# A change to a kernel

A Trainium2 kernel in raw Bass. Each change is traced through the code before it is run; then its result is given, and at the end why.

## The inputs

From the reference program:

~~~python
D_MODEL = 1024
BATCH = 1
SEQ = 512
DEPTH = 2
HEAD_DIM = 64
H_A = D_MODEL // HEAD_DIM
KV_A = 4
G_A = H_A // KV_A
WINDOW_A = 128
BLOCK_A = 128
H_B = D_MODEL // HEAD_DIM
DILATED_GROUPS = ((128, 1), (512, 4), (2048, 16))
N_GROUPS_B = len(DILATED_GROUPS)
BLOCK_B = 64
D_FF = -(-8 * D_MODEL // (3 * 256)) * 256
RMS_EPS = 1e-6
NEG = -1e30
DEPTH_2 = 1
CTX_LEN = 256
GRID_W = 64
H_M = 8
D_HM = 64
W_M = H_M * D_HM
H_R = 8
D_HR = 64
W_R = H_R * D_HR
MIX_W = W_M + W_R
W_LORA = 64
A_LORA = 64
G_LORA = 128
CONV_K = 3
CONV_CH = 2 * W_M + 3 * W_R
SECTION_WIDTHS = (W_M, W_M, W_R, W_R, W_R, W_M, W_M, 4 * H_M, W_LORA, W_LORA, A_LORA, G_LORA)
IN_COLS = sum(SECTION_WIDTHS)
SPLIT_POINTS = tuple(int(v) for v in np.cumsum(SECTION_WIDTHS)[:-1])
CHUNK = 64
N_GROUPS = 4
E_PER_GROUP = 8
N_EXPERTS = N_GROUPS * E_PER_GROUP
TOP_K_IN_GROUP = 2
D_EXPERT = 512
MOE_BLOCK = 256
ALPHA = (2.0 * DEPTH_2) ** 0.25
BETA = (8.0 * DEPTH_2) ** -0.25
DECAY_SCALE = math.exp(-0.5)
def setup_inputs(seed=0):
    out = dict(first_inputs(seed))
    for name, value in second_inputs(seed + 1).items():
        if name != "x":
            out[name + "_2"] = value
    return out
def setup_inputs(seed=0):
    import zlib
    import numpy as np
    out = dict(_drawn_inputs(seed))
    spreads = {}
    factors = {'norm_mix': 3.337,
     'sink_a': 21.344,
     'ctx_2': 3.955,
     'c_ctx_2': 3.542,
     'm_bias_i_2': 14.157,
     'm_bias_f_2': 2.698,
     'm_norm_w_2': 4.641,
     'r_kk_2': 138.409,
     'r_ka_2': 3.158,
     'r_norm_w_2': 4.119,
     'r_norm_b_2': 19.394,
     'ln2_b_2': 2.823,
     'rt_g_b_2': 19.681,
     'rt_e_b_2': 14.563}
    for name, (base, spread) in spreads.items():
        noise = np.random.default_rng([zlib.crc32(name.encode()), seed]).standard_normal(out[name].shape)
        drawn = base * np.exp(spread * noise) if base else spread * noise
        out[name] = jnp.asarray(drawn.astype(out[name].dtype))
    for name, factor in factors.items():
        out[name] = (out[name] * factor).astype(out[name].dtype)
    return out
~~~

## The kernel

This version passes the check below. Parts that the changes do not touch are left out, as marked.

~~~python
from contextlib import ExitStack
import numpy as np
import concourse.bass as bass
from concourse import mybir
F32 = mybir.dt.float32
F32R = mybir.dt.float32r
U32 = mybir.dt.uint32
ALU = mybir.AluOpType
ACT = mybir.ActivationFunctionType
AX = mybir.AxisListType
P = 128
D = 1024
DC = D // P
T = 512
TT = T // P
DH = 64
# ... lines 17 to 53 left out
    def end(self, units, ahead=0):
# ... lines 55 to 62 left out
    def feed(self, sp, units, ahead=RING, first=0):
# ... lines 64 to 69 left out
        whole = last // RING
# ... lines 71 to 79 left out
    whole = count // step if count // step >= least else 0
# ... lines 81 to 93 left out
    def semaphores(self, name, names):
        fresh = [self.nc.alloc_semaphore(f"{name}_{n}") for n in names]
        if self.retired:
            self.nc.clear_and_free_semaphores(self.retired)
        self.retired = fresh
        return fresh
# ... lines 100 to 179 left out
        def sb(n, shape, dt=F32):
            return ctx.enter_context(nc.sbuf_tensor(f"{name}_{n}", shape, dt))
        hidden = sb("hidden_hi", [P, FC, T], F32R), sb("hidden_lo", [P, FC, T], F32R)
        silu, whole = sb("silu", [P, 2, T]), sb("whole", [P, 2, T])
# ... lines 184 to 188 left out
        sq = Squares(c, x, squares_of, (squares, added_up))
        gate_done, silu_ready, whole_ready, hidden_hi_ready, hidden_ready, down_done, added = normed.use(rest)
        bank = c.bank
# ... lines 192 to 298 left out
        self.c, self.src, self.parts, self.rows, self.scale, self.shift, self.kept = c, src, parts, rows, scale, shift, kept
# ... lines 300 to 317 left out
    def center(self, dve):
        dve.wait_ge(self.summed, 1)
        dve.tensor_scalar(self.rows[:, 0, :], self.c.bank[7][:, 0:CTX], 1.0 / D, None, ALU.mult).then_inc(self.mean_ready, 1)
        dve.wait_ge(self.mean_ready, 1)
        for k in range(DC):
            dve.tensor_tensor(self.src[:, k, :], self.src[:, k, :], self.rows[:, 0, :], ALU.subtract).then_inc(self.centered, 1)
# ... lines 324 to 358 left out
        sq = Squares(c, x, ctx.enter_context(nc.sbuf_tensor(f"{name}_squares", [P, 2, T], F32)), (squared, added_up))
        bank = c.bank
# ... lines 361 to 440 left out
    bank = c.bank
# ... lines 442 to 445 left out
        chunk_done, copied, v_done, v_copied, scale_loaded, constants_loaded = normed.use(fresh)
# ... lines 447 to 533 left out
        def sb(n, shape):
            return ctx.enter_context(nc.sbuf_tensor(f"ada_{n}", shape, F32))
        self.c, self.w, self.cond, self.bias, self.mod, self.mod1 = c, w, cond, bias, mod, mod1
        self.n_out = 6 * DC
        self.groups = U_ADA // 2
        self.spread, self.pick, self.rows = sb("spread", [P, DC, ADA_WIDE]), sb("pick", [P, ADA_WIDE]), sb("rows", [P, self.n_out * P])
# ... lines 540 to 559 left out
        rows = self.rows[:, :].rearrange("p (m q i) -> p q m i", q=ADA_TILES, i=ADA_WIDE)
# ... lines 561 to 579 left out
def attention_stage(nc, c, w, items, name, sink, project=None, modulation=None):
    N = len(items)
# ... lines 582 to 586 left out
    with ExitStack() as ctx:
        def sb(n, shape):
            return ctx.enter_context(nc.sbuf_tensor(f"{name}_{n}", shape, F32))
# ... lines 590 to 602 left out
        pairs = project.pairs if project else 0
# ... lines 604 to 617 left out
        with nc.Block() as block:
# ... lines 619 to 746 left out
            def _(act):
# ... lines 748 to 751 left out
                for i in range(N + LAG):
                    if i < N:
                        it = items[i]
                        act.wait_ge(negtop_ready, i + 1)
                        for half in HALVES:
                            act.activation(prob[:, i % SB, half, 0:it.keys], prob[:, i % SB, half, 0:it.keys], ACT.Exp,
                                           bias=negtop[:, i, half:half + 1], accum_out=den[:, i, half:half + 1]).then_inc(prob_ready, 1)
# ... lines 759 to 781 left out
        rows = [slice(half * DH, (half + 1) * DH) for half in range(2)]
# ... lines 783 to 791 left out
def attention_b_items(qk, v, dist, o):
    items = []
    for m in range(DC):
        heads = [2 * m, 2 * m + 1]
        rows = [slice(half * DH, (half + 1) * DH) for half in range(2)]
        cols = [slice(h * DH, (h + 1) * DH) for h in heads]
# ... lines 798 to 808 left out
class ProjectB:
    chunks, pairs, units = 6, DC, U_QK_B * DC
    def __init__(self, c, h, qk, scale):
        self.c, self.h, self.qk, self.scale = c, h, qk, scale
    def copy(self, eng, w, pair, j, done, copied):
        n = pair * self.chunks + j
        if n % 2 == 0:
            eng.wait_ge(done, n // 2 + 1)
        else:
            eng.wait_ge(w.used, w.at + n // 2 + 1)
        src, dst, rstd = self.c.bank[7][:, :], self.qk[pair % 2][:, j, :], self.c.rstd[:, :]
        if j != 1:
            src, rstd = (v.rearrange("p (i r) -> p r i", r=4) for v in (src, rstd))
            dst = dst.rearrange("p (r i) -> p r i", r=4)
        if j % 2 == 0:
            eng.scalar_tensor_tensor(out=dst, in0=src, scalar=self.scale[:, pair:pair + 1], in1=rstd, op0=ALU.mult, op1=ALU.mult).then_inc(copied, 1)
        else:
            eng.tensor_tensor(dst, src, rstd, ALU.mult).then_inc(copied, 1)
def values_b_stage(nc, c, w, h, x, gain, v, dist, constants):
    with ExitStack() as ctx:
# ... lines 829 to 834 left out
        with nc.Block() as block:
# ... lines 836 to 870 left out
            def _(act):
# ... lines 872 to 875 left out
                for n in range(6):
# ... lines 877 to 882 left out
                    for t in range(2):
                        act.activation(v[:, n // 2, t, n % 2 * T:(n % 2 + 1) * T], c.bank[n % 2 * 4 + t][:, :], ACT.Copy,
                                       scale=columns(n, t)).then_inc(copied_act, 1)
# ... lines 886 to 897 left out
DM = 512
MC = DM // P
NH = 8
CTX = 256
TA = CTX + T
TAT = TA // P
# ... lines 904 to 906 left out
DECAY = float(np.exp(-0.5))
# ... lines 908 to 924 left out
        self.c, self.x, self.kept, self.h, self.scale, self.shift, self.pads, self.loads = c, x, kept, h, scale, shift, pads, loads
        self.z, self.sq = room[:, 0:DC, :], room[:, DC:DC + 2, :]
# ... lines 927 to 933 left out
        for to, of in self.loads:
# ... lines 935 to 999 left out
    def step(ins, wait=True):
# ... lines 1001 to 1007 left out
class Gates:
# ... lines 1009 to 1012 left out
        self.low, self.b, self.m, g.inter, self.reset = (buffer(n, i) for i, n in enumerate(("low", "bm", "m", "inter", "reset")))
        self.small = nc.alloc_sbuf_tensor_at("gates_small", [GR, 2, TAT], F32, offset=at + 4 * TA * 5)
        g.bm, g.rows = self.b, (self.low, self.reset, self.m)
    def use(self, semaphores):
        (self.dve_step, self.neg_ready, self.exp_ready, self.ln_ready, self.pre_ready, self.post_ready, self.turned, self.cleared) = semaphores
    def vector(self, dve):
        R = slice(0, GR)
        u, g, small = self.u, self.g, self.small
        low, m, b, reset = (x[R, :] for x in (self.low, self.m, self.b, self.reset))
        def tiles(x):
            return x.rearrange("p (j t) -> p j t", t=P)
# ... lines 1024 to 1047 left out
        for d in range(2):
            side = slice(SIDE[d], SIDE[d] + 8)
            end = 0 if d else P - 1
# ... lines 1051 to 1062 left out
        act.activation(b, b, ACT.Ln, bias=1.0).then_inc(self.ln_ready, 1)
# ... lines 1064 to 1074 left out
def project_in_stage(nc, c, w, h, u, pads, entry, gates, constants):
# ... lines 1076 to 1097 left out
    with nc.Block() as block:
# ... lines 1099 to 1114 left out
        def _(pe):
            entry.tensor(pe)
            for n, (kind, m) in enumerate(items):
# ... lines 1118 to 1123 left out
                wide = P // 2 if kind in ("la", "li", "lf") else P
# ... lines 1125 to 1188 left out
        def _(dve):
            entry.vector(dve)
            for m in range(CONV_CHUNKS):
# ... lines 1192 to 1196 left out
                def weight(dy, dx):
                    col = COLS["conv"] + (3 * dy + dx) * CONV_CHUNKS + m
# ... lines 1199 to 1224 left out
def gates_stage(nc, c, u, g, constants):
    cols_copied, spread, spread_copied, constants_loaded = c.semaphores("gates", ("cols_copied", "spread", "spread_copied", "constants_loaded"))
    with nc.Block() as block:
# ... lines 1228 to 1233 left out
        def _(pe):
            for d in range(2):
                for mm in range(MC):
# ... lines 1237 to 1240 left out
                    end = 0 if d else P - 1
# ... lines 1242 to 1254 left out
def mlstm_stage(nc, c, u, g, hsum):
    with ExitStack() as ctx:
        def sb(n, shape):
            return ctx.enter_context(nc.sbuf_tensor(f"ml_{n}", shape, F32))
# ... lines 1259 to 1273 left out
        with nc.Block() as block:
# ... lines 1275 to 1344 left out
            def _(dve):
# ... lines 1346 to 1360 left out
                def weigh(n):
                    for q in range(2):
                        i = first_of[n] + q
                        dve.wait_ge(exp_ready, i + 1)
# ... lines 1365 to 1371 left out
                for n, (d, p, t) in enumerate(steps):
                    following = shown[shown.index(n) + 1] if n in shown[:-1] else None
                    if p < TAT - 1:
# ... lines 1375 to 1378 left out
                        dve.tensor_tensor(kw[:, n % 2, :].rearrange("p (h e) -> p h e", e=DH),
                                          ktm[:, t, :].rearrange("p (h e) -> p h e", e=DH),
                                          wts.unsqueeze(2).broadcast_to([P, NH, DH]), ALU.mult).then_inc(kw_ready, 1)
# ... lines 1382 to 1388 left out
                    if t >= 2:
                        for q in range(2):
# ... lines 1391 to 1394 left out
                            dve.tensor_tensor(small[:, 0, i % 2, :], o[:, :, DH], g.cols[:, 2 * TAT + t, rows], ALU.max).then_inc(den_step, 1)
# ... lines 1396 to 1408 left out
                    if p < TAT - 1:
                        dve.wait_ge(gain_done, n + 1)
                        dve.tensor_tensor(state[:, d, :, :], state[:, d, :, :],
                                          g.decay[:, d, :, t:t + 1].broadcast_to([P, MC, DH + 1]), ALU.mult).then_inc(state_step, 1)
                        dve.wait_ge(state_step, 2 * n + 3)
                        dve.tensor_tensor(state[:, d, :, :], state[:, d, :, :],
# ... lines 1415 to 1428 stand in the diff
        small_at = c.ring_at + 4 * (RB * TAT * 4 * P + 3 * DM)
        edges = nc.alloc_sbuf_tensor_at("rp_edges", [P, 2, 2, MC, TAT], F32, offset=small_at)
        one_ka = nc.alloc_sbuf_tensor_at("rp_one_ka", [P, MC], F32, offset=small_at + 4 * 4 * MC * TAT)
        early = nc.alloc_sbuf_tensor_at("rp_early", [P, RB * TAT * 4 * P], F32, offset=c.ring_at)
        sq = early[:, 0:2 * TA].rearrange("p (i t) -> p i t", t=TA)
        rk = early[:, 2 * TA:2 * TA + 2 * T].rearrange("p (i t) -> p i t", t=T)
        grown = early[:, 2 * TA + 2 * T:2 * TA + 2 * T + MC * TA].rearrange("p (m t) -> p m t", t=TA)
# ... lines 1436 to 1458 stand in the diff
                for s in stored:
# ... lines 1460 to 1474 stand in the diff
                    else:
                        pe.wait_ge(padded, 1)
                    ms = slice(m * P, (m + 1) * P)
                    pe.matmul(c.wide[2][:, 0:T], lowrank[:, 1, ms], u.la[:, CTX:TA], start=True, stop=True)
                    pe.matmul(c.wide[2][:, T:TA], lowrank[:, 1, ms], u.la[:, 0:CTX], start=True, stop=True).then_inc(a_done, 1)
                def squares(m):
                    pe.wait_ge(sq_ready, m + 1)
                    rows = slice(32 * m, 32 * m + 32)
                    pe.matmul(c.wide[3][rows, 0:T], c.same[:, 48:80], sq[:, m % 2, CTX:TA], start=True, stop=True)
                    pe.matmul(c.wide[3][rows, T:TA], c.same[:, 48:80], sq[:, m % 2, 0:CTX], start=True, stop=True).then_inc(square_summed, 1)
                def spread_root(m):
                    pe.wait_ge(rn_ready, 1)
                    pe.wait_ge(heads_ready, 1)
                    if m >= 1:
                        pe.wait_ge(kh_ready, m)
                    pe.matmul(c.wide[3][:, 0:T], heads[:, m, :], rn[:, 0:T], start=True, stop=True)
                    pe.matmul(c.wide[3][:, T:TA], heads[:, m, :], rn[:, T:TA], start=True, stop=True).then_inc(spread, 1)
                def bonus(m):
                    pe.wait_ge(rk_ready, m + 1)
                    if m < 2:
                        pe.wait_ge(a_ready, MC)
                    else:
                        pe.wait_ge(bonus_ready, m - 1)
                    pe.matmul(c.bank[4 + m % 2][:, :], c.same[:, :], rk[:, m % 2, :], start=True, stop=True).then_inc(bonus_done, 1)
                def gate(m):
                    if m < 2:
                        pe.wait_ge(bonus_ready, m + 3)
                    else:
                        pe.wait_ge(g_ready, m - 1)
                    pe.matmul(c.bank[4 + m % 2][:, :], lowrank[:, 2, m * P:(m + 1) * P], u.lg[:, :], start=True, stop=True).then_inc(g_done, 1)
                def turn(t):
                    if t < 2:
                        pe.wait_ge(kh_ready, MC)
                    else:
                        pe.wait_ge(v_copied, t - 1)
# ... lines 1510 to 1582 stand in the diff
                        gate(2 * i - 2)
                        gate(2 * i - 1)
                    if i in (3, 4, 5):
                        values(2 * i - 6)
                        values(2 * i - 5)
                act.wait_ge(edge_ready, 2)
# ... lines 1589 to 1617 stand in the diff
                    dve.wait_ge(grown_ready, m + 1)
                    dve.tensor_tensor(r.kmod[:, m, :], grown[:, m, :], kk[:, m, :], ALU.mult).then_inc(kmod_ready, 1)
                    dve.wait_ge(kmod_ready, m + 1)
                    if m >= 2:
                        dve.wait_ge(bonus_done, m - 1)
                    dve.scalar_tensor_tensor(out=rk[:, m % 2, :], in0=rr[:, m, CTX:TA], scalar=col("r_bonus", m), in1=r.kmod[:, m, CTX:TA],
                                             op0=ALU.mult, op1=ALU.mult).then_inc(rk_ready, 1)
                def minus(m):
                    dve.wait_ge(kh_ready, m + 1)
                    dve.wait_ge(grown_ready, m + 1)
                    dve.scalar_tensor_tensor(out=r.a[:, m, :], in0=r.a[:, m, :], scalar=-1.0, in1=r.kh[:, m, :], op0=ALU.mult,
                                             op1=ALU.mult).then_inc(minus_ready, 1)
                def bonus(m):
                    dve.wait_ge(bonus_done, m + 1)
                    dve.tensor_tensor(r.bonus[:, m, :], c.bank[4 + m % 2][:, :], rv[:, m, CTX:TA], ALU.mult).then_inc(bonus_ready, 1)
                step = chain_of(dve, gain_step)
                def gain(d):
                    step(dve.tensor_tensor(f.gain[:, d, :, :], edges[:, d, 1, :, :], edges[:, d, 0, :, :], ALU.subtract))
                    pairs = list(zip(ORDER[d], ORDER[d][1:]))
                    for now, then in pairs:
                        add = dve.tensor_tensor(f.gain[:, d, :, now:now + 1], f.gain[:, d, :, now:now + 1], edges[:, d, 0, :, then:then + 1], ALU.add)
                        if (now, then) == pairs[-1]:
# ... lines 1640 to 1658 stand in the diff
                dve.reciprocal(rn[:, :], rn[:, :]).then_inc(rn_ready, 1)
                keys(0)
                norm(0)
# ... lines 1662 to 1672 left out
                bonus(2)
                minus(3)
                bonus(3)
# ... lines 1676 to 1696 stand in the diff
    with ExitStack() as ctx:
        def sb(n, shape, dt=F32):
            return ctx.enter_context(nc.sbuf_tensor(f"rw_{n}", shape, dt))
        both = range(2)
        G = [nc.alloc_sbuf_tensor_at("rw_G0", [P, 2, NH, 4 * P], F32, offset=room.ring_at), sb("G1", [P, 2, NH, 4 * P])]
        F = [nc.alloc_sbuf_tensor_at("rw_F0", [P, 2, MC, 4, P], F32, offset=room.x_at), sb("F1", [P, 2, MC, 4, P])]
# ... lines 1703 to 1705 left out
        tm = [sb(f"tm{d}", [P, 2, DM]) for d in both]
        base, U = [sb(f"base{d}", [P, NH, DH]) for d in both], [sb(f"U{d}", [P, NH, DH]) for d in both]
        baseT = [base[d][:, :, :].rearrange("p h e -> p (h e)").rearrange("p (m t) -> p m t", t=P) for d in both]
        S, S2 = [sb(f"S{d}", [P, MC, DH]) for d in both], [sb(f"S2{d}", [P, MC, DH]) for d in both]
        sq, st = base[0][:, :, :].rearrange("p h e -> p (h e)"), sb("st", [P, TT, 4, NH])
# ... lines 1711 to 1713 left out
        fresh = c.semaphores("rw", [f"{n}{d}" for n in names for d in both] + ["norm_step", "var_ready", "root_ready", "normed", "turned", "mixed", "masks_loaded",
# ... lines 1715 to 1719 left out
        norm_step, var_ready, root_ready, normed, turned, mixed_ready, masks_loaded, x_taken, rows_stored = fresh[2 * len(names):]
# ... lines 1721 to 1738 left out
        with nc.Block() as block:
            @block.sync
            def _(sp):
                for p in range(TAT):
# ... lines 1743 to 1746 left out
                    if p == 0:
                        for to, of in masks.loads:
                            sp.dma_start(to, of).then_inc(masks_loaded, 16)
                    if p == 2:
                        for to, of in stores:
                            sp.dma_start(to, of, allow_slow_non_contiguous=True).then_inc(rows_stored, 16)
                sp.wait_ge(rows_stored, 16 * len(stores))
            @block.gpsimd
            def _(pool):
                def fill(p, d):
# ... lines 1757 to 1759 left out
                    for y in (X, XT):
                        pool.tensor_copy(y[d][:, p % 2, :, :], masks.ident[:, :].unsqueeze(1).broadcast_to([P, NH, DH])).then_inc(filled[d], 1)
# ... lines 1762 to 1784 left out
            def _(pe):
# ... lines 1786 to 1797 left out
                def pairs(p, d, m):
# ... lines 1799 to 2128 left out
class HeadNorm:
    NAMES = ("hn_heads_ready", "hn_summed", "hn_centered", "hn_squared", "hn_square_summed", "hn_var_ready", "hn_root_ready", "hn_rstd_ready",
             "hn_gain_ready", "hn_spread", "hn_shift_ready", "hn_scaled", "hn_gained", "hn_mixed_ready", "x_back")
    def __init__(self, ctx, nc, c, mixed, g, bonus):
        self.c, self.g, self.bonus = c, g, bonus
        self.y = [mixed[:, MC + m, :] for m in range(MC)]
        self.sq, self.gain = (ctx.enter_context(nc.sbuf_tensor(f"hn_{n}", [P, MC, T], F32)) for n in ("sq", "gain"))
# ... lines 2136 to 2142 left out
    def col(self, name, m):
        return self.c.cols[:, COLS[name] + m:COLS[name] + m + 1]
# ... lines 2145 to 2218 left out
def route_stage(nc, c, w, o, x, kept, g, bonus, rows, hT, consts, loads, route, tokens):
    NR = E_GROUPS + EXPERTS
    rt, rt_bias, iota, earlier, pairs = consts
    with ExitStack() as ctx:
        def sb(n, shape, dt=F32):
            return ctx.enter_context(nc.sbuf_tensor(f"rt_{n}", shape, dt))
# ... lines 2225 to 2227 left out
        eg, sums, group = sb("eg", [P, TT, E_GROUPS]), sb("sums", [P, TT, 8]), sb("group", [P, TT])
        oh, pick, own = sb("oh", [P, TT, E_GROUPS]), sb("pick", [P, TT, E_GROUPS, E_EACH]), sb("own", [P, TT, E_EACH])
# ... lines 2230 to 2244 left out
        before, total = counts[:, 0:TT * EXPERTS], counts[:, TT * EXPERTS:]
        logits, SLOTS_AT = c.bank[2][:, 0:TT * NR], c.bank[1][:, 0:2 * P]
        TURN = c.wide[0], c.wide[2]
        with nc.Block() as block:
# ... lines 2249 to 2350 left out
            def _(dve):
# ... lines 2352 to 2354 left out
                for t in range(TT):
# ... lines 2356 to 2359 left out
                    for half in range(2):
                        cols = slice(half * T, (half + 1) * T)
# ... lines 2362 to 2420 left out
                def spread(v):
# ... lines 2422 to 2472 left out
        def sb(n, shape, dt=F32):
            return ctx.enter_context(nc.sbuf_tensor(f"ex_{n}", shape, dt))
        w_hi, w_lo = [sb(f"w_hi{i}", [P, UNIT], F32R) for i in range(RING)], [sb(f"w_lo{i}", [P, UNIT], F32R) for i in range(RING)]
        rows, results = route.tokens, sb("results", [P, 2, D])
# ... lines 2477 to 2681 left out
def tail_stage(nc, c, route, pair_rows, rows, rows_loaded, out):
    with ExitStack() as ctx:
        def sb(n, shape):
            return ctx.enter_context(nc.sbuf_tensor(f"tail_{n}", shape, F32))
        both, x = sb("both", [P, TT, 2, D]), route.normed
# ... lines 2687 to 2689 left out
        loaded, (grown, scaled, summed, gated, added, placed, stored) = fresh[:TT], fresh[TT:]
# ... lines 2691 to 2723 left out
def load_stage(nc, pairs, name):
    done = nc.alloc_semaphore(name)
# ... lines 2726 to 2733 left out
def second_block(nc, c, w, a, x, mod, mod1, ctx_parts, out, upto, dump):
    with ExitStack() as block_ctx:
        def sb(n, shape, dt=F32):
            return block_ctx.enter_context(nc.sbuf_tensor(n, shape, dt))
# ... lines 2738 to 2744 left out
        tokens, pair_rows = [nc.dram_tensor(n, shape, F32, kind="Internal").ap() for n, shape in (("tokens", [T, D]), ("pair_rows_out", [2 * T, D]))]
# ... lines 2746 to 2749 left out
        with ExitStack() as mixer_ctx:
            def sm(n, shape, dt=F32):
                return mixer_ctx.enter_context(nc.sbuf_tensor(n, shape, dt))
# ... lines 2753 to 2765 left out
            with ExitStack() as in_ctx:
                def si(n, shape, dt=F32):
                    return in_ctx.enter_context(nc.sbuf_tensor(n, shape, dt))
# ... lines 2769 to 2771 left out
                with ExitStack() as m_ctx:
                    def smm(n, shape, dt=F32):
                        return m_ctx.enter_context(nc.sbuf_tensor(n, shape, dt))
# ... lines 2775 to 2779 left out
                    with ExitStack() as p_ctx:
                        def sp_(n, shape, dt=F32):
                            return p_ctx.enter_context(nc.sbuf_tensor(n, shape, dt))
# ... lines 2783 to 2797 left out
                        r.lowrank = nc.alloc_sbuf_tensor_at("lowrank", [P, 3, DM], F32, offset=c.ring_at + 4 * 2 * TAT * 4 * P)
                        constants = [(u.pair[:, :, :], a["pair_rows"]), (u.never[:, :, :], a["never"])]
                        project_in_stage(nc, c, w, h_parts, u, pads, entry, gates, constants)
                    if upto == 6:
                        return dump(u.conv)
                    g.cols = smm("gate_cols", [P, 3 * TAT, GR])
                    g.sc = nc.alloc_sbuf_tensor_at("ml_sc", [P, 4, 4, P], F32, offset=c.ring_at)
                    g.hout = raw[:, 2 * DM:3 * DM].rearrange("p (i e t) -> p i e t", i=2, t=DH)
                    g.qi, g.decay = view(4096, 2 * MC, T).rearrange("p (d m) t -> p d m t", d=2), smm("decay", [P, 2, MC, TAT])
                    g.ktm = view(8192, TAT, DM)
                    g.kw, g.expo = view(2048, 2, DM), view(3072, 8, P).rearrange("p (i e) t -> p i e t", i=2)
                    gates_stage(nc, c, u, g, [(r.lowrank[:, :, :], a["lowrank"])])
                    mlstm_stage(nc, c, u, g, hsum)
# ... lines 2811 to 2817 stand in the diff
                masks.level = r_ctx.enter_context(nc.sbuf_tensor("level_mask", [P, 2, LEVELS - 1, DH], U32))
                masks.ident = r_ctx.enter_context(nc.sbuf_tensor("half_ident", [P, DH], F32))
                masks.loads = [(masks.ident[:, :], a["half_ident"]), (masks.level[:, :, :, :], a["level_mask"]), (masks.pair[:, :, :], a["pair_mask"])]
# ... lines 2821 to 2823 left out
            if upto == 8:
                return dump(mixed)
            rt, rt_bias = sm("rt", [P, DC, E_GROUPS + EXPERTS]), sm("rt_bias", [P, E_GROUPS + EXPERTS])
            iota, earlier, pairs = sm("iota", [P, P]), sm("earlier", [P, P]), sm("pairs", [P, 2, TT, 2])
# ... lines 2828 to 2834 left out
        rows, rows_loaded = Bag(), nc.alloc_semaphore("tail_rows_loaded")
        rows.gate, rows.scale, rows.shift = [sb(f"tail_row_{n}", [P, D])[:, :] for n in ("g2", "ln2_g", "ln2_b")]
# ... lines 2837 to 2842 left out
COLS = {}
def columns(names):
    at = 0
    for n, wide in names:
        COLS[n] = at
# ... lines 2848 to 2852 left out
def first_block(nc, c, w, a, x, mod, mod1, ctx_parts, upto, dump):
    with ExitStack() as first:
        h = tuple(first.enter_context(nc.sbuf_tensor(n, [P, DC, T], F32R)) for n in ("h_hi", "h_lo"))
        w.hi = [first.enter_context(nc.sbuf_tensor(f"unit_hi{i}", [P, UNIT], F32R)) for i in range(2)]
        c.rstd, c.squares = (first.enter_context(nc.sbuf_tensor(n, [P, T], F32)) for n in ("rstd", "squares"))
        c.rstd_columns = first.enter_context(nc.sbuf_tensor("rstd_columns", [P, 2, TT], F32))
        with ExitStack() as layer:
            def sl(n, shape):
                return layer.enter_context(nc.sbuf_tensor(n, shape, F32))
            q, k_, v, o = sl("q_a", [P, DC, T]), sl("k_a", [P, 2, T]), sl("v_a", [P, TT, 2 * P]), sl("o_a", [P, DC, T])
            dist, sink, scale = sl("dist_a", [P, 3 * P]), sl("sink", [P, HEADS]), sl("q_scale_a", [P, DC])
# ... lines 2864 to 2879 left out
        with ExitStack() as layer:
            def sl(n, shape, dt=F32):
                return layer.enter_context(nc.sbuf_tensor(n, shape, dt))
# ... lines 2883 to 2885 left out
            dist, scale = sl("dist_b", [P, TT, T + 2 * P], mybir.dt.bfloat16), sl("q_scale_b", [P, DC])
# ... lines 2887 to 2896 left out
def program(nc, a, out, upto=99, dump=None):
    with ExitStack() as ctx:
        def sb(n, shape, dt=F32):
            return ctx.enter_context(nc.sbuf_tensor(n, shape, dt))
# ... lines 2901 to 2907 left out
        c.wide = [ctx.enter_context(nc.psum_tensor(f"wide{i}", [P, 1024], F32)) for i in range(4)]
        c.bank = [c.wide[i // 2][:, i % 2 * 512:(i % 2 + 1) * 512] for i in range(8)]
        c.ident = sb("ident", [P, P])
        c.ones = sb("ones", [P, P])
        c.cols = sb("cols", [P, N_COLS])
        c.x_at = -(-nc.sbuf_base // 32) * 32
# ... lines 2914 to 2946 left out
def first_block_units(i):
    order = [m // 4 * 8 + m % 4 + 4 * half for m in range(DC) for half in range(2)]
# ... lines 2949 to 2961 left out
    for m in range(DC):
        cols = slice(m * P, (m + 1) * P)
# ... lines 2964 to 2967 left out
def second_block_units(i):
# ... lines 2969 to 2971 left out
    zeros = np.zeros((D, P), w_in.dtype)
# ... lines 2973 to 2983 left out
def distances():
# ... lines 2985 to 2988 left out
    own = np.abs(i - np.arange(P)[None, :])
# ... lines 2990 to 2995 left out
def query_scales():
    heads_a = [[m // 4 * 8 + m % 4 + 4 * half for half in range(2)] for m in range(DC)]
    heads_b = [[2 * m + half for half in range(2)] for m in range(DC)]
    return [np.repeat(np.array([[DH ** -0.5 / -slopes()[h] for h in hs] for hs in heads], np.float32).T, DH, 0) for heads in (heads_a, heads_b)]
def mixer_constants():
    pair = np.zeros((P, 8, P), np.float32)
    for d in range(2):
        for h in range(NH):
            pair[SIDE[d] + h, d * MC + h // 2, h % 2 * DH:h % 2 * DH + DH] = 1
    i = np.arange(P)
    same = (i[:, None] // DH == i[None, :] // DH).astype(np.float32)
    before = [i[:, None] < i[None, :], i[:, None] > i[None, :]]
    upto = [b | np.eye(P, dtype=bool) for b in before]
    never = np.stack([np.where(u_, 0, -1e30) for u_ in upto], 1).astype(np.float32)
# ... lines 3010 to 3015 stand in the diff
        high, low = i[:, None] >> k & 1, i[None, :] >> k & 1
        level[:, 0, k, :] = in_block & (high == 1) & (low == 0)
        level[:, 1, k, :] = in_block & (high == 0) & (low == 1)
    return {"pair_rows": pair, "same": same, "never": never, "pair_mask": pair_mask,
# ... lines 3020 to 3026 stand in the diff
    i = {k: np.asarray(v) for k, v in i.items()}
    dist_a, dist_b = distances()
    q_scale_a, q_scale_b = query_scales()
    of = lambda name: i[name + "_2"][0].reshape(-1)
    cols = [i["norm_mix"][0], i["norm_mix"][1], i["norm_ffn"][0], i["norm_ffn"][1], i["norm_final"], of("conv_w"), of("r_w0"),
            of("r_a0"), of("r_kk"), of("r_ka"), of("r_bonus"), of("m_norm_w"), of("r_norm_w"), of("r_norm_b")]
    gate_bias = np.zeros((64, 2), np.float32)
    for n, name in enumerate(("m_bias_i_2", "m_bias_f_2")):
        gate_bias[0:NH, n], gate_bias[32:32 + NH, n] = i[name][0]
    lowrank = np.zeros((P, 3, DM), np.float32)
# ... lines 3037 to 3042 stand in the diff
        "ctx": feature_major(i["ctx_2"][0]),
        "cond": np.ascontiguousarray(np.stack([feature_columns(i["c_2"][0]), feature_columns(i["c_ctx_2"])], 2)),
        "ada_b": np.ascontiguousarray(feature_columns(i["b_ada_2"][0])),
        "cols": np.ascontiguousarray(np.concatenate([feature_columns(v) for v in cols], 1)),
        "gate_bias": gate_bias,
        "lowrank": lowrank,
        "rt": np.ascontiguousarray(rt.reshape(DC, P, -1).transpose(1, 0, 2)),
        "rt_bias": np.concatenate([i["rt_g_b_2"][0], i["rt_e_b_2"][0]]),
        "ln_rows": np.stack([i[name + "_2"][0] for name in ("ln1_g", "ln1_b", "ln2_g", "ln2_b")]),
        "ident": np.eye(P, dtype=np.float32),
        "dist_a": dist_a,
        "dist_b": dist_b,
# ... lines 3055 to 3061 stand in the diff
    from concourse.bass_utils import run_bass_kernel_spmd
    nc = bacc.Bacc("TRN2", target_bir_lowering=False, num_devices=1)
    arrays = {"in_" + k: v for k, v in arrays_of(inputs).items()}
# ... lines 3065 to 3068 left out
    return np.ascontiguousarray(result.transpose(1, 0, 2).reshape(T, D))[None]
~~~

## The check

Each version is built for the chip and then run in the instruction-level simulator with its race detector on. The run must end, and the outputs must be finite and agree with the reference within bounds. A version can fail by a data race, a semaphore race, a deadlock, NaN or inf, wrong values, a read of memory that it has not written, or a refusal by the build. The simulator fills memory that was never written with NaN and refuses most reads of bytes that still belong to an earlier tile. The race detector takes semaphore waits and drains, with what follows from them, as order. Queue order serves between TensorE's matmuls and transposes, except in the row-tile case below; on another engine it does not order a compute instruction's write after an earlier compute instruction's read, whatever the distance. It also counts as data races, when nothing orders them, two engines on one PSUM bank and 32-partition quadrant, reads included; two matmuls from different row tiles of one tiling mode into one bank and quadrant; and two Pool instructions in which different Q7 cores both read or both write the same 16 partitions, the cores being counted from each operand's start partition. A wait on an engine's compute instruction covers its earlier compute instructions. Most reads of SBUF or PSUM bytes last written under another tensor's name are refused, padding included.

## Change 1, to the kernel above

~~~diff
--- before.py
+++ after.py
@@ -1415,14 +1415,13 @@
                                           GAIN[n % 2][:, 0:MC * (DH + 1)].rearrange("p (m e) -> p m e", e=DH + 1),
                                           ALU.add).then_inc(state_step, 1)
 LEVELS = 7
-def rwkv_prepare_stage(nc, c, u, r, f):
+def rwkv_prepare_stage(nc, c, u, r, f, rates_of):
     N = 2 * MC
     RB = 2
     with ExitStack() as ctx:
         def sb(n, shape):
             return ctx.enter_context(nc.sbuf_tensor(f"rp_{n}", shape, F32))
-        sg, cum = sb("sg", [P, N, TA]), sb("cum", [P, RB, TA])
-        rn, resets = sb("rn", [P, TA]), [nc.alloc_sbuf_tensor_at("rp_reset0", [P, TA], F32, offset=c.x_at + 4 * RB * (2 * TA + 8)), sb("reset1", [P, TA])]
+        sg, rn, rates = sb("sg", [P, TAT, 2, DM]), sb("rn", [P, TA]), sb("rates", [P, DM + 2 * (P + 2)])
         up = nc.alloc_sbuf_tensor_at("rp_up", [P, RB, TA], F32, offset=c.x_at)
         down = nc.alloc_sbuf_tensor_at("rp_down", [P, RB, TAT, P + 1], F32, offset=c.x_at + 4 * RB * TA)
         out = nc.alloc_sbuf_tensor_at("rp_out", [P, RB, TAT, 4, P], F32, offset=c.ring_at)
@@ -1436,23 +1435,28 @@
         heads = early[:, 2 * TA + 2 * T + MC * TA:2 * TA + 2 * T + MC * TA + MC * P].rearrange("p (m q) -> p m q", q=P)
         lowrank = r.lowrank
         (z_done, sg_ready, kap_ready, sq_ready, square_summed, a_done, a_ready, grown_ready, safe_ready, root_ready, rn_ready, heads_ready,
-         spread, kh_ready, kmod_ready, rk_ready, minus_ready, bonus_done, bonus_ready, g_done, g_ready, turned, v_copied, reset_ready, scanned,
-         edges_ready, s_ready, exp_ready, m_done, stored0, stored1, one_ka_ready, gain_step, edge_ready, gain_ready, padded) = c.semaphores("rp", (
+         spread, kh_ready, kmod_ready, rk_ready, minus_ready, bonus_done, bonus_ready, g_done, g_ready, turned, v_copied, rates_loaded, summed,
+         edges_ready, exp_ready, m_done, stored0, stored1, one_ka_ready, gain_step, edge_ready, gain_ready, padded) = c.semaphores("rp", (
              "z_done", "sg_ready", "kap_ready", "sq_ready", "square_summed", "a_done", "a_ready", "grown_ready", "safe_ready", "root_ready",
              "rn_ready", "heads_ready", "spread", "kh_ready", "kmod_ready", "rk_ready", "minus_ready", "bonus_done", "bonus_ready", "g_done",
-             "g_ready", "turned", "v_copied", "reset_ready", "scanned", "edges_ready", "s_ready", "exp_ready", "m_done",
+             "g_ready", "turned", "v_copied", "rates_loaded", "summed", "edges_ready", "exp_ready", "m_done",
              "stored0", "stored1", "one_ka_ready", "gain_step", "edge_ready", "gain_ready", "padded"))
         stored = stored0, stored1
         col = lambda name, m: c.cols[:, COLS[name] + m:COLS[name] + m + 1]
         rr, kk, rv = (u.conv[:, n * MC:(n + 1) * MC, :] for n in (2, 3, 4))
         order = [(m, d) for m in range(MC) for d in range(2)]
-        mid, end = (63, 64), (P - 1, 0)
+        offset, since = rates[:, 0:DM], rates[:, DM:].rearrange("p (d t) -> p d t", d=2)
         own, other = (slice(1, P + 1), slice(0, P)), (slice(0, P), slice(1, P + 1))
         def tiles(x):
             return x.rearrange("p (j t) -> p j t", t=P)
+        def halves(x):
+            return x.rearrange("p (h j) t -> p h j t", h=2)
+        def sums(i):
+            return c.wide[i % 2][:, :].rearrange("p (h x) -> p h x", h=2)[:, :, 0:3 * (P + 2)].rearrange("p h (j t) -> p h j t", t=P + 2)
         with nc.Block() as block:
             @block.sync
             def _(sp):
+                sp.dma_start(rates[:, :], rates_of).then_inc(rates_loaded, 16)
                 for i, (m, d) in enumerate(order):
                     sp.wait_ge(m_done, i + 1)
                     sp.dma_start(f.scratch[d, :, :, m].rearrange("t p a x -> p t a x"), out[:, i % RB, :, :, :]).then_inc(stored[i % RB], 16)
@@ -1460,15 +1464,24 @@
                     sp.wait_ge(s, 16 * N // RB)
             @block.tensor
             def _(pe):
-                def z(m):
-                    if m >= 1:
-                        pe.wait_ge(sg_ready, 2 * m)
-                    for to, of in ((slice(0, T), slice(CTX, TA)), (slice(T, TA), slice(0, CTX))):
-                        for d in range(2):
-                            rows = slice(64 * d, 64 * d + 64)
-                            mm = pe.matmul(c.wide[d][:, to], lowrank[rows, 0, m * P:(m + 1) * P], u.lw[rows, of], start=True, stop=True)
-                            if to.start == T:
-                                mm.then_inc(z_done, 1)
+                def z(n):
+                    j, d = n // 2, n % 2
+                    if n == 0:
+                        pe.wait_ge(rates_loaded, 16)
+                    if n >= 4:
+                        pe.wait_ge(sg_ready, n - 3)
+                    rows = slice(64 * d, 64 * d + 64)
+                    pe.matmul(c.bank[n % 4][:, :], c.ones[rows, :], offset[rows, :], start=True, stop=False)
+                    pe.matmul(c.bank[n % 4][:, :], u.lw[rows, j * P:(j + 1) * P], lowrank[rows, 0, :], start=False, stop=True).then_inc(z_done, 1)
+                def summed_up(i):
+                    m, d = order[i]
+                    if i < 2:
+                        pe.wait_ge(sg_ready, 2 * TAT)
+                    else:
+                        pe.wait_ge(exp_ready, i - 1)
+                    for j in range(TAT):
+                        mm = pe.matmul(sums(i)[:, j // 3, j % 3, :], sg[:, j, d, m * P:(m + 1) * P], since[:, d, :], start=True, stop=True)
+                    mm.then_inc(summed, 1)
                 def a(m):
                     if m >= 1:
                         pe.wait_ge(a_ready, m)
@@ -1510,73 +1523,73 @@
                     for m in range(MC):
                         mm = pe.matmul(c.bank[6 + t % 2][:, m * P:(m + 1) * P], rv[:, m, t * P:(t + 1) * P], c.ident[:, :], start=True, stop=True)
                     mm.then_inc(turned, 1)
-                z(0)
-                a(0)
                 for m in range(MC):
                     squares(m)
+                a(0)
+                for n in range(4):
+                    z(n)
                 for m in range(1, MC):
                     a(m)
-                z(1)
                 spread_root(0)
                 spread_root(1)
                 bonus(0)
-                z(2)
                 spread_root(2)
                 bonus(1)
                 spread_root(3)
-                z(3)
+                for n in range(4, 2 * TAT):
+                    z(n)
                 bonus(2)
                 bonus(3)
+                summed_up(0)
+                summed_up(1)
                 for m in range(MC):
                     gate(m)
                 for t in range(TAT):
+                    summed_up(t + 2)
                     turn(t)
             @block.scalar
             def _(act):
-                def sigmoid(i):
-                    m, d = order[i]
-                    b = c.cols[:, COLS["r_w0"] + d * MC + m:COLS["r_w0"] + d * MC + m + 1]
-                    act.wait_ge(z_done, i + 1)
-                    act.activation(sg[:, i, CTX:TA], c.wide[i % 2][:, 0:T], ACT.Sigmoid, bias=b)
-                    act.activation(sg[:, i, 0:CTX], c.wide[i % 2][:, T:TA], ACT.Sigmoid, bias=b).then_inc(sg_ready, 1)
+                def sigmoid(n):
+                    act.wait_ge(z_done, n + 1)
+                    act.activation(sg[:, n // 2, n % 2, :], c.bank[n % 4][:, :], ACT.Sigmoid).then_inc(sg_ready, 1)
                 def rate(m):
                     act.wait_ge(a_done, m + 1)
                     act.activation(r.a[:, m, CTX:TA], c.wide[2][:, 0:T], ACT.Sigmoid, bias=col("r_a0", m))
                     act.activation(r.a[:, m, 0:CTX], c.wide[2][:, T:TA], ACT.Sigmoid, bias=col("r_a0", m)).then_inc(a_ready, 1)
                 def exponents(i):
                     m, d = order[i]
-                    act.wait_ge(s_ready, i + 1)
+                    act.wait_ge(summed, i + 1)
                     if i >= RB:
                         act.wait_ge(m_done, i - RB + 1)
-                    act.activation(down[:, i % RB, :, own[d]], tiles(cum[:, i % RB, :]), ACT.Exp, scale=-DECAY)
-                    act.activation(down[:, i % RB, :, P * d:P * d + 1], edges[:, d, 0, m, :].unsqueeze(2), ACT.Exp, scale=DECAY)
-                    act.activation(up[:, i % RB, :], cum[:, i % RB, :], ACT.Exp, scale=DECAY).then_inc(exp_ready, 1)
+                    act.activation(halves(down[:, i % RB, :, own[d]]), sums(i)[:, :, :, 0:P], ACT.Exp, scale=-DECAY)
+                    act.activation(halves(down[:, i % RB, :, P * d:P * d + 1]), sums(i)[:, :, :, P:P + 1], ACT.Exp, scale=DECAY)
+                    act.copy(edges[:, d, :, m, :].rearrange("p e (h j) -> p e h j", h=2),
+                             sums(i)[:, :, :, P:P + 2].rearrange("p h j e -> p e h j")).then_inc(edges_ready, 1)
+                    act.activation(halves(tiles(up[:, i % RB, :])), sums(i)[:, :, :, 0:P], ACT.Exp, scale=DECAY).then_inc(exp_ready, 1)
                 def gate(m):
                     act.wait_ge(g_done, m + 1)
                     act.copy(r.g[:, m, :], c.bank[4 + m % 2][:, :]).then_inc(g_ready, 1)
                 def values(t):
                     act.wait_ge(turned, t + 1)
                     act.copy(r.vtm[:, t, :], c.bank[6 + t % 2][:, :]).then_inc(v_copied, 1)
-                sigmoid(0)
-                sigmoid(1)
                 for m in range(MC):
-                    act.activation(r.kh[:, m, :], kk[:, m, :], ACT.Copy, scale=col("r_kk", m)).then_inc(kap_ready, 1)
-                    act.wait_ge(kap_ready, m + 1)
                     if m >= 2:
                         act.wait_ge(square_summed, m - 1)
-                    act.activation(sq[:, m % 2, :], r.kh[:, m, :], ACT.Square).then_inc(sq_ready, 1)
-                rate(0)
-                rate(1)
+                    act.activation(sq[:, m % 2, :], kk[:, m, :], ACT.Square, scale=col("r_kk", m)).then_inc(sq_ready, 1)
+                for m in range(2):
+                    act.activation(r.kh[:, m, :], kk[:, m, :], ACT.Copy, scale=col("r_kk", m)).then_inc(kap_ready, 1)
                 act.wait_ge(safe_ready, 1)
                 act.activation(rn[:, :], rn[:, :], ACT.Sqrt).then_inc(root_ready, 1)
-                rate(2)
-                rate(3)
+                for m in range(2, MC):
+                    act.activation(r.kh[:, m, :], kk[:, m, :], ACT.Copy, scale=col("r_kk", m)).then_inc(kap_ready, 1)
                 act.wait_ge(one_ka_ready, 1)
-                act.wait_ge(a_ready, MC)
                 for m in range(MC):
+                    rate(m)
+                for m in range(MC):
+                    act.wait_ge(a_ready, m + 1)
                     act.activation(grown[:, m, :], r.a[:, m, :], ACT.Identity, bias=one_ka[:, m:m + 1], scale=col("r_ka", m)).then_inc(grown_ready, 1)
-                for i in range(2, N):
-                    sigmoid(i)
+                for n in range(2 * TAT):
+                    sigmoid(n)
                 for i in range(N):
                     exponents(i)
                     if i in (1, 2):
@@ -1589,29 +1602,9 @@
                 act.activation(f.gain[:, :, :, :], f.gain[:, :, :, :], ACT.Exp, scale=-DECAY).then_inc(gain_ready, 1)
             @block.vector
             def _(dve):
-                def scan(i):
-                    m, d = order[i]
-                    s_, q, reset = sg[:, i, :], cum[:, i % RB, :], resets[d]
-                    dve.wait_ge(sg_ready, i + 1)
-                    if i >= RB:
-                        dve.wait_ge(exp_ready, i - RB + 1)
-                    if d == 0:
-                        dve.tensor_tensor_scan(q, reset[:, :], s_, 0.0, ALU.mult, ALU.add).then_inc(scanned, 1)
-                    else:
-                        dve.tensor_tensor_scan(q[:, ::-1], reset[:, ::-1], s_[:, ::-1], 0.0, ALU.mult, ALU.add).then_inc(scanned, 1)
-                def edge(i):
-                    m, d = order[i]
-                    q = cum[:, i % RB, :]
-                    dve.wait_ge(scanned, i + 1)
-                    dve.tensor_copy(edges[:, d, 0, m, :], q[:, mid[d]:TA:P]).then_inc(edges_ready, 1)
-                    dve.tensor_copy(edges[:, d, 1, m, :], q[:, end[d]:TA:P]).then_inc(edges_ready, 1)
-                def center(i):
-                    m, d = order[i]
-                    q = cum[:, i % RB, :]
-                    dve.wait_ge(edges_ready, 2 * i + 2)
-                    dve.tensor_tensor(tiles(q), tiles(q), edges[:, d, 0, m, :].unsqueeze(2).broadcast_to([P, TAT, P]), ALU.subtract).then_inc(s_ready, 1)
                 def norm(m):
                     dve.wait_ge(spread, m + 1)
+                    dve.wait_ge(kap_ready, m + 1)
                     dve.tensor_tensor(r.kh[:, m, CTX:TA], r.kh[:, m, CTX:TA], c.wide[3][:, 0:T], ALU.mult)
                     dve.tensor_tensor(r.kh[:, m, 0:CTX], r.kh[:, m, 0:CTX], c.wide[3][:, T:TA], ALU.mult).then_inc(kh_ready, 1)
                 def keys(m):
@@ -1640,19 +1633,9 @@
                             add.then_inc(edge_ready, 1)
                         else:
                             step(add)
-                dve.memset(resets[0][:, :], 1.0).then_inc(reset_ready, 1)
-                dve.memset(resets[1][:, :], 1.0).then_inc(reset_ready, 1)
                 dve.memset(u.la[64:P, :], 0.0).then_inc(padded, 1)
                 dve.tensor_scalar(one_ka[:, :], c.cols[:, COLS["r_ka"]:COLS["r_ka"] + MC], -1.0, 1.0, ALU.mult, ALU.add).then_inc(one_ka_ready, 1)
-                dve.wait_ge(reset_ready, 2)
-                dve.memset(resets[0][:, 0:TA:P], 0.0).then_inc(reset_ready, 1)
-                dve.memset(resets[1][:, P - 1:TA:P], 0.0).then_inc(reset_ready, 1)
                 dve.tensor_copy(heads.rearrange("p m (a q) -> p (m a) q", a=2), c.ident[:, 0:P:16].unsqueeze(2).broadcast_to([P, 2 * MC, DH])).then_inc(heads_ready, 1)
-                dve.wait_ge(reset_ready, 4)
-                for i in range(RB):
-                    scan(i)
-                    edge(i)
-                    center(i)
                 dve.wait_ge(square_summed, MC)
                 dve.tensor_scalar(rn[:, :], c.wide[3][:, 0:TA], 1e-24, None, ALU.max).then_inc(safe_ready, 1)
                 dve.wait_ge(root_ready, 1)
@@ -1676,21 +1659,16 @@
                 dve.wait_ge(minus_ready, MC)
                 for i, (m, d) in enumerate(order):
                     x = out[:, i % RB, :, :, :]
-                    dve.wait_ge(exp_ready, i + 1)
-                    if i + RB < N:
-                        scan(i + RB)
-                    elif i == N - RB:
+                    if i == N - 1:
+                        dve.wait_ge(edges_ready, N)
                         gain(0)
                         gain(1)
+                    dve.wait_ge(exp_ready, i + 1)
                     if i >= RB:
                         dve.wait_ge(stored[i % RB], 16 * (i // RB))
                     dve.tensor_tensor(x[:, :, 1, :], tiles(rr[:, m, :]), down[:, i % RB, :, own[d]], ALU.mult)
-                    if i + RB < N:
-                        edge(i + RB)
                     dve.tensor_tensor(x[:, :, 0, :], tiles(r.kh[:, m, :]), down[:, i % RB, :, other[d]], ALU.mult)
                     dve.tensor_tensor(x[:, :, 2, :], tiles(r.a[:, m, :]), tiles(up[:, i % RB, :]), ALU.mult)
-                    if i + RB < N:
-                        center(i + RB)
                     dve.tensor_tensor(x[:, :, 3, :], tiles(r.kmod[:, m, :]), tiles(up[:, i % RB, :]), ALU.mult).then_inc(m_done, 1)
 SLOTS = 4
 def rwkv_stage(nc, c, r, f, masks, hsum, mixed, mo, room, stores):
@@ -2811,7 +2789,7 @@
                     if upto == 7:
                         return dump(hsum)
                 r.a, r.kh, r.kmod = u.conv[:, 0:MC, :], u.conv[:, MC:2 * MC, :], u.conv[:, 3 * MC:4 * MC, :]
-                rwkv_prepare_stage(nc, c, u, r, f)
+                rwkv_prepare_stage(nc, c, u, r, f, a["rates"])
             with ExitStack() as r_ctx:
                 masks = Bag()
                 masks.pair = r_ctx.enter_context(nc.sbuf_tensor("pair_mask", [P, 2, 4 * P], F32))
@@ -3010,6 +2988,8 @@
     pair_mask = np.stack([np.concatenate([np.roll(b, DH, 0), u_, b, u_], 1) for b, u_ in zip(before, upto)], 1).astype(np.float32)
     token = P * np.arange(TT)[None, :, None] + i[:, None, None] + np.zeros((1, 1, 2), int)
     pairs = np.stack([token, 2 * token + np.arange(2)], 3).transpose(0, 2, 1, 3).astype(np.float32) + 1
+    whole = np.ones((P, 1), bool)
+    since = [np.concatenate([u_.astype(np.float32) - u_[:, mid:mid + 1], u_[:, mid:mid + 1], whole], 1) for u_, mid in zip(upto, (DH - 1, DH))]
     level = np.zeros((P, 2, LEVELS - 1, P), np.uint32)
     for k in range(LEVELS - 1):
         in_block = i[:, None] >> (k + 1) == i[None, :] >> (k + 1)
@@ -3020,7 +3000,7 @@
             "level_mask": np.concatenate([level[:DH, :, :, :DH], level[DH:, :, :, DH:]]),
             "half_ident": np.tile(np.eye(DH, dtype=np.float32), (2, 1)),
             "iota": np.tile(np.arange(P, dtype=np.float32), (P, 1)),
-            "earlier": before[0].astype(np.float32), "pairs": pairs}
+            "earlier": before[0].astype(np.float32), "pairs": pairs, "since": np.concatenate(since, 1)}
 def feature_major(v):
     return np.ascontiguousarray(v.T.reshape(-1, P, v.shape[0]).transpose(1, 0, 2))
 def arrays_of(i):
@@ -3037,6 +3017,9 @@
     lowrank[:, 0, :] = i["r_wB_2"][0].reshape(P, DM)
     lowrank[:64, 1, :], lowrank[:, 2, :] = i["r_aB_2"][0], i["r_gB_2"][0]
     rt = np.concatenate([i["rt_g_2"][0], i["rt_e_2"][0]], 1)
+    constants = mixer_constants()
+    offset = np.zeros((P, DM), np.float32)
+    offset[0::DH] = i["r_w0_2"][0].reshape(2, DM)
     return {
         "weights": np.concatenate([*first_block_units(i), *second_block_units(i)]),
         "x": feature_major(i["x"][0]),
@@ -3055,7 +3038,8 @@
         "q_scale_a": np.ascontiguousarray(q_scale_a),
         "q_scale_b": np.ascontiguousarray(q_scale_b),
         "sink": np.ascontiguousarray(i["sink_a"][0]),
-        **mixer_constants(),
+        "rates": np.concatenate([offset, constants.pop("since")], 1).astype(np.float32),
+        **constants,
     }
 def kernel(**inputs):
     import concourse.bacc as bacc
~~~

### Trace

1. Hunks in order.
- Allocation: `cum` and `resets` go. `sg` becomes [P, 6, 2, 512]. New `rates` is [P, 512+260].
- Semaphores: `rates_loaded` and `summed` replace `reset_ready`, `scanned`, `s_ready`. New views are `offset`, `since`, `halves` and `sums(i)` on wide[i%2]. SP loads `rates`.
- PE: `z(n)` for n=0..11 into bank n%4. `summed_up(i)` into wide[i%2]. The order is changed.
- ACT: `sigmoid(n)`; `exponents` reads PSUM and writes `edges`; Square reads `kk` directly; the order is changed.
- DVE: scan, edge and center are removed. `norm` waits on `kap_ready`. `gain` moves to i==7.
- Host: `since`, `offset`, `rates`.

2. Host shapes. Each `since` has 128+1+1=130 columns, two give 260, and `rates` has 772, equal to `DM + 2 * (P + 2)`. `offset[0::DH]` fills rows 0 and 64 with w0[d]. The ones matmul over rows 64d..64d+63 therefore adds w0[d] to every token row. Shapes agree.

3. Orientation of `since`. The matmul gives out[ch, t] = Σ_s sg[s, ch]·since[s, t]. `before[0][s,t]` is s<t, so `upto[0]` is s≤t, the forward cumulative sum. Subtracting column 63 centres it as `center` did. Column 128 is the sum up to the middle, the old edges[0] with mid (63, 64). Column 129 is the whole tile, the old edges[1]. For d=1, s≥t with mid 64 matches the reversed scan. Tile j of `u.lw` spans all of TA, as `tiles` does. The values follow the old formula.

4. `sums(i)` layout. Half h is one 512-column bank. Three outputs of 130 columns sit at 0, 130 and 260, ending at 390, inside the bank. Each is a lone start/stop matmul. The Trainium skill, "PSUM — Partial Sum Buffer", says `first_mm` clears bits and not data, so earlier outputs stay readable. The page's warning about two open groups does not apply: each `z(n)` group opens and closes on adjacent instructions. ACT operands have at most three free dims (e, h, j).

5. Banks of `z(n)`. n=0 uses bank 0 with rows 0:64, n=1 bank 1 with rows 64:128, n=2 bank 2 with rows 0:64, n=3 bank 3 with rows 64:128. n=4 returns to bank 0 with rows 0:64. Bank parity equals d, so each bank sees one row tile. `sg_ready >= n-3` for n=4 is 1, which is sigmoid(0), the reader of bank 0. For n=11 it is 8, sigmoid(7), bank 3. `summed_up` is a full-K matmul and waits `sg_ready >= 12`. For i≥2 it waits `exp_ready >= i-1`, set by the last ACT instruction of exponents(i-2), the reader of the same wide tile.

6. Deadlock? PE runs squares(0..3), a(0), z(0..3), a(1..3), then the spread and bonus steps.
- ACT Square m≥2 needs `square_summed >= m-1`, which PE supplies.
- Sqrt needs `safe_ready`, which needs `square_summed` 4.
- rate(0..3) then releases a(1..3).
- spread_root needs `rn_ready` and `kh_ready`. norm needs `kap_ready`, and all four copies come before rate.
- keys needs `grown_ready`, which comes before the sigmoids. z(4..11) interleave with sigmoid(0..7).
- Tail: gate(2) needs g_ready 1, issued at ACT i=1 after exponents(1), which needs `summed` 2. gate(0) and gate(1) need bonus_ready 3 and 4, which DVE gives before its loop.
- exponents(2) needs `summed` 3. summed_up(2) follows PE gate(3), which needs g_ready 2 from i=1.
- ACT gate(2,3) come at i=2. At i=3, values(0,1) need turn(1), which follows summed_up(3), which needs exp 2. At i=5, values(5) needs turn(5), which follows summed_up(7), which needs `exp_ready` 6 from exponents(5), already issued. At i=4, turn(3) follows summed_up(5), needing exp 4. At i=3, exp 4 is also given.
- DVE at i=7 waits `edges_ready` 8, from exponents(7). That needs `m_done` 6, given at DVE i=5.
No cycle appears.

7. `edges` writes moved from DVE to ACT. `edges` sits at `small_at`, past `out`. 4·(6144+1536) bytes puts it after `lowrank` (offset 4·6144, 1536 floats), so it overlaps neither. The readers in `gain` wait `edges_ready >= 8`, one increment per i, so all eight copies are covered.

8. Aliased writes: `down` and `up` at `x_at`, first written by ACT after `summed` ≥ 1. `down` gets 128 columns through `own[d]` and the extra column at P·d, so all 129 are written. The WAR against DVE is covered by `m_done >= i-1`. `out` aliases `early` (sq, rk, grown, heads). The first DVE write follows `exp_ready` 1, which follows `summed` 1. That follows PE bonus(3) and spread_root(3) in matmul order, and ACT's grown writes, which precede exponents(0). DVE's own reads of `grown` are covered by `kmod_ready` waits.

9. `r.kh` is `u.conv[:, 4:8]` and `kk` is `u.conv[:, 12:16]`, the same bytes as `r.kmod`. DVE `keys(m)` writes `r.kmod` over `kk`. ACT reads `kk` in Square and in the `kh` copies. keys waits `grown_ready >= m+1`, raised by a later ACT instruction, and a wait covers that engine's earlier instructions. The overwrite is ordered.

10. The removed `act.wait_ge(kap_ready, m+1)` guarded Square reading `kh`; Square no longer reads it. `norm` now waits `kap_ready >= m+1` itself. The `sq` slot reuse keeps `square_summed >= m-1`. grown(m) waits `a_ready >= m+1` for its same-engine read of `r.a`.

11. PSUM engine pairs.
- wide[3]: the squares writes precede the DVE read (`square_summed` 4), and spread_root follows through `rn_ready`.
- wide[2] (banks 4, 5): bonus(0,1) wait `a_ready` 4.
- turn writes banks 6, 7 after `kh_ready` 4; ACT reads them later.
- Banks 0–3 are read by ACT only.
- ACT gate reads bank 4+m%2, last read by DVE bonus, and PE gate waits `bonus_ready >= m+3`.
- The squares outputs at partitions 32m are unchanged.

12. `rates` first use. z(0) waits `rates_loaded` 16, and `since` is read later on PE. The tile takes freed space and is written by DMA at block start. Ordering against the previous stage rests on the block boundary. `padded` comes after the `u.la` memset, waited in a(0).

13. Space. The old tiles were sg 8·768 + cum 2·768 + reset1 768 = 8448 floats. The new ones are sg 6144 + rates 772 = 6916 floats. The stage shrinks.

14. Precision. The triangular fp32 matmul sums at most 128 sigmoids with weights 0 and ±1, and the exponent range is as before. Square with `scale` computes (kk·r_kk)², the same quantity.

15. No fault was found in counts, banks or values. The riskiest new accesses are the half-K `z(n)` matmuls from two row tiles, closed by `c.bank[n % 4]` with `d = n % 2`. The overwrite of `kk` by `keys` is next, closed by `dve.wait_ge(grown_ready, m + 1)`. The remaining risk lies in the DVE lines left out and in the builder's acceptance of the strided `edges` copy. The version should pass.

Verdict before the run: it passes the check (chance of passing: 72 in 100).

### Result

The version passed the check.

## Why change 1 passed

A near version failed with a data race:

~~~text
PsumBankConflict: PSUM bank conflict (core 0): Activation READ(wide0) and the earlier DVE READ(wide0) both use PSUM bank 0, partitions 0-31, and nothing orders them: the earlier instruction is DVE instruction #1632 and engine Activation is only synchronized with DVE instructions through #1625.
Prior Instruction I-14362 : DVE TensorCopy wait:S[rp_summed]>=1 out=[dt.float32@rp_edges_13957_set:[[96, 128], [24, 2], [1, 6]]] in=[dt.float32@wide0_set+128:[[1024, 128], [1, 2], [512, 2], [130, 3]]]  update:S[rp_edges_ready]++1
[cut]
~~~

From that version to this one:

~~~diff
--- before.py
+++ after.py
@@ -1480,5 +1480,4 @@
                     else:
                         pe.wait_ge(exp_ready, i - 1)
-                        pe.wait_ge(edges_ready, i - 1)
                     for j in range(TAT):
                         mm = pe.matmul(sums(i)[:, j // 3, j % 3, :], sg[:, j, d, m * P:(m + 1) * P], since[:, d, :], start=True, stop=True)
@@ -1565,4 +1564,6 @@
                     act.activation(halves(down[:, i % RB, :, own[d]]), sums(i)[:, :, :, 0:P], ACT.Exp, scale=-DECAY)
                     act.activation(halves(down[:, i % RB, :, P * d:P * d + 1]), sums(i)[:, :, :, P:P + 1], ACT.Exp, scale=DECAY)
+                    act.copy(edges[:, d, :, m, :].rearrange("p e (h j) -> p e h j", h=2),
+                             sums(i)[:, :, :, P:P + 2].rearrange("p h j e -> p e h j")).then_inc(edges_ready, 1)
                     act.activation(halves(tiles(up[:, i % RB, :])), sums(i)[:, :, :, 0:P], ACT.Exp, scale=DECAY).then_inc(exp_ready, 1)
                 def gate(m):
@@ -1602,9 +1603,4 @@
             @block.vector
             def _(dve):
-                def edge(i):
-                    m, d = order[i]
-                    dve.wait_ge(summed, i + 1)
-                    dve.tensor_copy(edges[:, d, :, m, :].rearrange("p e (h j) -> p e h j", h=2),
-                                    sums(i)[:, :, :, P:P + 2].rearrange("p h j e -> p e h j")).then_inc(edges_ready, 1)
                 def norm(m):
                     dve.wait_ge(spread, m + 1)
@@ -1664,5 +1660,4 @@
                 for i, (m, d) in enumerate(order):
                     x = out[:, i % RB, :, :, :]
-                    edge(i)
                     if i == N - 1:
                         dve.wait_ge(edges_ready, N)
~~~

The most fragile place is the set of readers of `sums(i)`, which lies in `c.wide[i % 2]`, banks 0 to 3. The deciding rule is in the check's statement and in the Trainium skill, "PSUM — Partial Sum Buffer": two engines on one bank and quadrant collide, reads against reads included, even on disjoint columns. The page reports status 1004 and mostly wrong read data.

The near version copied `edges` on DVE in `edge(i)`, behind `dve.wait_ge(summed, i + 1)`, while `exponents(i)` waited only on `summed` and `m_done`. Nothing ordered the two readers of one tile. The message names the DVE side: I-14362 waits `rp_summed>=1` and reads `wide0_set+128` with steps `[1, 2], [512, 2], [130, 3]`, which is columns `P:P + 2` of `sums(0)`. The Activation read is likely an Exp of `exponents(0)`; the message is cut there.

This version does the copy with `act.copy(edges[:, d, :, m, :]...)`, so ScalarE is the only reader of those banks in this stage. The copy stands before the activation that increments `exp_ready`, and a wait on an engine's compute instruction covers its earlier compute instructions. So `pe.wait_ge(exp_ready, i - 1)` also protects the copy from the overwrite by `summed_up(i)`, and `pe.wait_ge(edges_ready, i - 1)` could go. `dve.wait_ge(edges_ready, N)` orders `gain` after all 8 copies. A chip run: not run.

The trace in hindsight. Step 11 decided it with "Banks 0–3 are read by ACT only", supported by step 5 on `exp_ready`. Step 15 ranked other accesses as riskiest and did not name this one.

One claim in step 11 is false: "PE gate waits `bonus_ready >= m+3`" holds for m = 0 and 1; for m = 2 and 3 the wait is `g_ready >= m - 1`.

Steps 6 and 8 rested partly on the left-out DVE call order, and step 12 on the block boundary. The result settles, for the build and the simulator, the strided `edges` copy, the first use of `rates` and the precision of the triangular matmul.

To carry over. When a change moves a result from SBUF into PSUM and several instructions read it, list the reading engines per bank and quadrant: two engines that wait on the same producer semaphore are still unordered against each other, even on disjoint columns.
